# A change to a kernel

A Trainium2 kernel in raw Bass. Each change is traced through the code before it is run; then its result is given, and at the end why.

## The inputs

From the reference program:

~~~python
D_MODEL = 1024
BATCH = 1
SEQ = 256
DEPTH = 2
MEM_LEN = 256
HEAD_DIM = 64
LRU_WIDTH = 256
LRU_BLOCKS = 4
LRU_BLOCK = LRU_WIDTH // LRU_BLOCKS
CONV_WIDTH = 4
LRU_C = 8.0
FOX_HEADS = 8
FOX_WIDTH = FOX_HEADS * HEAD_DIM
RET_HEADS = 4
RET_WIDTH = RET_HEADS * HEAD_DIM
MIX_WIDTH = LRU_WIDTH + FOX_WIDTH + RET_WIDTH
SPLIT_SIZES = (LRU_WIDTH, LRU_WIDTH, FOX_WIDTH, FOX_WIDTH, FOX_WIDTH, FOX_HEADS, RET_WIDTH, RET_WIDTH, RET_WIDTH, RET_WIDTH)
IN_WIDTH = sum(SPLIT_SIZES)
CROSS_HEADS = 4
CROSS_HEAD_DIM = D_MODEL // CROSS_HEADS
D_FF = ((8 * D_MODEL + 3 * 256 - 1) // (3 * 256)) * 256
Q_BLOCK = 128
RET_CHUNK = 128
ROPE_THETA = 10000.0
EPS = 1e-6
DEPTH_2 = 1
D_MIX = D_MODEL
N_HEADS = 8
N_KV_HEADS = 2
D_ATTN = N_HEADS * HEAD_DIM
D_KV = N_KV_HEADS * HEAD_DIM
WINDOW = 128
BLOCK = 128
D_GMLP = D_MIX - D_ATTN
CHUNK = 128
N_GMLP_GROUPS = 8
GMLP_GROUP_DIM = D_GMLP // N_GMLP_GROUPS
D_IN = D_ATTN + 2 * D_KV + 2 * D_GMLP
N_EXPERTS = 16
CAPACITY_FACTOR = 2
def setup_inputs(seed=0):
    out = dict(first_inputs(seed))
    for name, value in second_inputs(seed + 1).items():
        if name != "x":
            out[name + "_2"] = value
    return out
def setup_inputs(seed=0):
    import zlib
    import numpy as np
    out = dict(_drawn_inputs(seed))
    spreads = {}
    factors = {'b_rg': 8.0,
     'b_ig': 8.0,
     'post_ffn_g': 3.208,
     'b_ada_2': 6.329,
     'norm_pre_mix_2': 3.564,
     'norm_post_mix_2': 4.075,
     'sink_2': 64.0,
     'sgu_ln_g_2': 21.609,
     'sgu_ln_b_2': 200.0,
     'b_s_2': 5.673,
     'norm_out_attn_2': 5.071,
     'norm_out_gmlp_2': 5.338,
     'norm_post_ffn_2': 4.462}
    for name, (base, spread) in spreads.items():
        noise = np.random.default_rng([zlib.crc32(name.encode()), seed]).standard_normal(out[name].shape)
        drawn = base * np.exp(spread * noise) if base else spread * noise
        out[name] = __import__('jax').numpy.asarray(drawn.astype(out[name].dtype))
    for name, factor in factors.items():
        out[name] = (out[name] * factor).astype(out[name].dtype)
    return out
~~~

## The kernel

This version passes the check below. Parts that the changes do not touch are left out, as marked.

~~~python
from contextlib import ExitStack
import math
import numpy as np
import concourse.bass as bass
from concourse import mybir
F32 = mybir.dt.float32
I32 = mybir.dt.int32
F32R = mybir.dt.float32r
ALU = mybir.AluOpType
ACT = mybir.ActivationFunctionType
AX = mybir.AxisListType
EPS = 1e-6
# ... lines 13 to 35 left out
        own = np.where(diff >= 0, np.exp(gamma[h] * np.maximum(diff, 0)), 0.0) / 8
# ... lines 37 to 55 left out
    def up(self, family, *key, by=1):
        n = self.count[family] = self.count.get(family, 0) + by
        assert ((family, *key) not in self.value) if self.first else self.value[(family, *key)] == (family, n), (family, key)
        self.value[(family, *key)] = (family, n)
        return self.sem(family), by
    def step(self, family):
        self.count[family] = self.count.get(family, 0) + 1
        return self.sem(family), 1
# ... lines 64 to 67 left out
    def at(self, *name):
        family, n = self.value.get(name, (name[0], 1)) if self.first else self.value[name]
        return self.sem(family), n
# ... lines 71 to 75 left out
class Banks:
    def __init__(self):
        self.uses, self.reset = {}, None
        self.begin()
    def begin(self):
        self.next, self.held, self.n = 0, {}, [0] * 4
    def take(self, name, hold):
        i = self.next % 4
        while i in self.held.values():
            i = (i + 1) % 4
        self.next = i + 1
        self.n[i] += 1
        self.uses[name] = (i, self.n[i])
        if hold:
            self.held[name] = i
        return i, self.n[i]
    def give(self, name, i):
        self.n[i] += 1
        self.uses[name] = (i, self.n[i])
# ... lines 95 to 113 left out
    def step(self, n=1):
        for _ in range(n):
            for jobs in self.lanes:
                if jobs:
                    try:
                        next(jobs[0])
                    except StopIteration:
                        jobs.pop(0)
# ... lines 122 to 128 left out
def two(ap):
    return ap.rearrange("p (a b) -> p a b", a=2)
def part(pair, *ix):
    return [x[ix] for x in pair]
def memory(nc, ctx):
    M = Memory()
    def sb(name, shape, dt=F32, at=ctx):
        return at.enter_context(nc.sbuf_tensor(name, shape, dt))
    M.PS = ctx.enter_context(nc.psum_tensor("PS", [128, 8, 512], F32))
    C1, N1 = sb("C1", [128, NCONST + 512 + 3584]), sb("N1", [128, 4096])
    M.CST, M.AD = C1[:, 0:NCONST], [C1[:, NCONST + 256 * i:NCONST + 256 + 256 * i] for i in range(2)]
    J1 = C1[:, NCONST + 512:NCONST + 512 + 3584]
    M.ID = M.CST[:, 0:128]
    M.XN, M.GA = (N1[:, 2048 * i:2048 * i + 2048].rearrange("p (a b) -> p a b", a=2) for i in range(2))
    M.PP = [J1[:, 512 * i:512 + 512 * i] for i in range(3)]
    M.PQ = [J1[:, 1536 + 512 * i:2048 + 512 * i] for i in range(2)]
    M.JK = J1[:, 2560:3584]
    M.DG, M.D2, M.D3 = (M.JK[:, 256 * i:256 * i + 256] for i in range(1, 4))
    M.TEMP = [M.D2, M.D3, M.JK[:, 0:256]]
    M.SQ = M.JK[:, 256:768]
    M.PT = sb("PT", [128, PC["n"]])
    M.X = sb("X", [128, 2, 1024])
    M.WR = sb("WR", [128, 8, 16])
    M.T = sb("T", [128, 288])
    M.CSN = sb("CSN", [128, 4, 32])
    M.WF = sb("WF", [128, 8, 8])
    M.ONE = sb("ONE", [128, 8], F32R)
    M.FH, M.FL = (sb(n, [128, 64], F32R)[:, 0:64].rearrange("p (a b) -> p a b", a=8) for n in ("FH", "FL"))
    with ExitStack() as first:
        M.S = sb("S", [128, 10240], F32, first)
        M.BD = sb("BD", [128, 4, 128], F32, first)
        M.MEM = [sb(n, [128, 8, 256], F32R, first) for n in ("MEMh", "MEMl")]
        M.HT = [sb(n, [128, 8, 256], F32R, first) for n in ("HTh", "HTl")]
        M.W = sb("W", [128, 2048 * NW], F32, first)
        M.WH = [sb(f"WH{i}", [128, 2048], F32R, first) for i in range(2)]
        M.WL = [sb(f"WL{i}", [128, 2048], F32R, first) for i in range(2)]
        M.MX = [sb(n, [128, 8, 256], F32R, first) for n in ("MXh", "MXl")]
    M.XS = sb("XS", [128, 8, 512])
    M.XP = [sb(f"XP{i}", [128, 2, 1024], F32R) for i in range(2)]
    M.SEL = sb("SEL", [128, 2, 512], F32R)
    sb("under", [128, 1024])
    WB = sb("WB", [128, BIG * 5])
    M.SLG = sb("SLG", [128, 2, 512])
    M.HF = N1[:, 0:2048].rearrange("p (a b) -> p a b", a=8)
    M.YA = N1[:, 0:2048].rearrange("p (a b) -> p a b", a=2)
    M.W1 = N1[:, 2048:3072].rearrange("p (a b) -> p a b", a=4)
    M.PLACE = [(10240 + BIG * i, 10240 + BIG * i + BIG) for i in range(5)]
    M.PLACE.insert(1, None)
    M.BIG = [WB[:, BIG * i:BIG * i + BIG] for i in range(5)]
# ... lines 178 to 183 left out
    M.GB = view(9216, 1024)
    M.NSQ = (view(7168, 1024), view(8192, 1024))
    M.QT, M.KT, M.V = view(0, 4, 256), view(1024, 4, 256), view(2048, 2, 512)
    M.XC, M.LY = view(3072, 2, 256), view(3584, 2, 256)
    M.A1, M.A2, M.A3, M.A4 = (view(4096 + 512 * i, 2, 256) for i in range(4))
    M.LX = view(5120, 2, 259)
    M.RQ, M.RK, M.RV, M.RG = (view(6144 + 512 * i, 2, 256) for i in range(4))
    M.QR, M.KR, M.S1 = view(8192, 2, 256), view(8704, 2, 256), view(9216, 2, 256)
    M.R1, M.R2 = (v.rearrange("p (t h f) -> p t h f", t=2, h=4) for v in (M.DG, M.D2))
    M.ZF = [v[0:8, :] for v in (M.DG, M.D2, M.D3, M.JK[:, 0:256])]
    M.CC, M.CN = [M.MX[0][0:8, 6 + i, :] for i in range(2)], [M.MX[1][0:8, 6 + i, :] for i in range(2)]
    M.ANG = M.S[:, 9216:9280].rearrange("p (t f) -> p t f", t=2)
    M.TURNS = M.S[:, 9280:9344].rearrange("p (t f) -> p t f", t=2)
    M.REST = M.S[:, 9344:9472].rearrange("p (s t f) -> p s t f", s=2, t=2)
    M.CQ, M.TMP = view(0, 8, 256), view(0, 2, 1024)
    M.CV, M.CK = M.XN, N1[:, 2048:4096].rearrange("p (a b) -> p a b", a=8)
    M.A = [view(512 * i, 2, 256) for i in range(2)]
    M.AW = [view(3072 + 2048 * i, 8, 256) for i in range(2)]
    M.K2, M.V2 = view(1024, 2, 256), view(1536, 2, 128)
    M.VG, M.UG = view(1792, 2, 512), view(2816, 2, 512)
    M.G1, M.G2 = view(3840, 2, 512), view(4864, 2, 512)
    M.WS, M.LN = view(5888, 8, 128), view(6912, 2, 512)
    M.AT, M.GM = view(7936, 2, 512), view(8960, 2, 512)
    M.HD = [view(4096 + 704 * i, 704) for i in range(2)]
    M.HH = [view(5504 + 704 * i, 22, 32) for i in range(2)]
    M.SG = [view(6912 + 256 * i, 256) for i in range(2)]
    M.R4 = two(M.D3)
    M.DN = [view(8192 + 1024 * i, 2, 512) for i in range(2)]
    M.small, at = {}, 0
# ... lines 213 to 217 left out
        M.small[name] = M.T[:, at:at + n]
        at += n
    return M
def tensor_program(e, C):
    up, at, same, M = C.sig.up, C.sig.at, C.sig.same, C.M
    PS, HT, MX, MEM, X, S = M.PS, M.HT, M.MX, M.MEM, M.X, M.S
# ... lines 224 to 226 left out
    def take(name, hold=False):
        i, k = C.banks.take(name, hold)
        if k > 1:
            e.wait_ge(C.sig.sem(f"bank{i}"), k - 1)
        return PS[:, 4 + i, :]
    def free(*use):
        return C.free(use)
    def drop(name):
        C.banks.held.pop(name)
    def mm(o, l, r, start, stop):
        return e.matmul(o, l, r, start=start, stop=stop, skip_group_check=True)
# ... lines 238 to 247 left out
    def proj_t(name, l, n, src, to, off=0, norm=None):
        m, u = unit(name, l, "cols", n, off)
        ps = two(take(to, hold=True))
        for j in range(2):
            for k in range(8):
                if norm and j == 0 and k % 2 == 0:
                    e.wait_ge(*at("biased_low", k + 1) if norm == ("mix2",) else free("turn", norm, k))
# ... lines 255 to 261 left out
    def proj_r(name, l, n, src, to, off=0):
        m, u = unit(name, l, "cols", n, off)
        ps = two(take(to, hold=True))
# ... lines 265 to 271 left out
        drop(to)
        same(("full", *to), ("unit", m))
    def y_unit(name, l, n, src, y, of=None, start=False, last=False):
        m, u = unit(name, l, "rows", n)
        for t in range(2):
            for h in range(2):
                for k in range(2):
                    if start and k == 0 and of:
                        e.wait_ge(*at("yfree", *of, t, h))
                    ins = mm3(PS[:, 2 * t + h, :], part(src, slice(None), k, slice(128 * t, 128 * t + 128)),
                              part(u, slice(None), k, slice(512 * h, 512 * h + 512)), start and k == 0, last and k == 1)
                if last and not (t and h):
                    ins.then_inc(*up("yfull", *y, t, h))
# ... lines 285 to 287 left out
        if last:
            same(("yfull", *y, 1, 1), ("unit", m))
            same(("y", *y), ("unit", m))
        return m
    def out_unit(name, l, n, y, **kw):
        return y_unit(name, l, n, part(MX, slice(None), slice(2 * n, 2 * n + 2)), y, **kw)
    def turning(name, srcs, chunks, by=None, eighths=False):
        for k0 in range(0, chunks, 2):
            ps = two(take(("turn", name, k0)))
            for k in range(2):
                for t in range(2):
                    o, i = ps[:, k, 128 * t:128 * t + 128], srcs[t][:, 128 * (k0 + k):128 * (k0 + k) + 128]
                    if eighths:
                        i = srcs[t].rearrange("p (q k) -> p k q", k=8)[:, k0 + k, :]
                    ins = e.transpose(o, i, M.ID) if by is None else mm(o, i, by[:, 128 * t:128 * t + 128], True, True)
            ins.then_inc(*up("full", "turn", name, k0))
# ... lines 304 to 314 stand in the diff
        else:
# ... lines 316 to 329 stand in the diff
        fill(layer, *units[-1])
        beside.finish(nrm)
    def ada_sum(i):
        n = ADA[i]
        sec, j = n // 4, n % 4
        ps, acc, ones = take(("ada", n)), M.AD[i % 2], M.CST[:, C_ONES:C_ONES + 128]
        e.wait_ge(*at("ada_acc", n))
        if sec in (2, 5):
            ins = mm(ps[:, 0:256], ones, acc, True, True)
        elif sec in (3, 4):
            for k in range(8):
                ins = mm(ps[32 * j:32 * j + 32, k:k + 1], acc.rearrange("p (q k) -> p k q", k=8)[:, k, :], ones[:, 0:1], True, True)
        else:
            for k in range(2):
                ins = mm(ps[:, k:k + 1], acc[:, 128 * k:128 * k + 128], ones[:, 0:1], True, True)
        ins.then_inc(*up("ada_sum", n))
    def mixer(l):
        def forget():
            yield
            e.wait_ge(*at("forget_split", l))
            ps = take(("fz", l))
            for k in range(8):
                ins = mm3(ps[0:8, 0:256], (M.FH[:, k, :], M.FL[:, k, :]), part(HT, slice(None), k), k == 0, k == 7)
# ... lines 353 to 357 left out
        def parameters():
            for _ in range(8):
                yield
        def recurrence():
            for _ in range(4):
# ... lines 363 to 407 left out
        def values(h):
# ... lines 409 to 414 left out
            mm(ps[po:po + 64, 128:256], M.V[:, 1, 64 * h:64 * h + 64], Q[:, 256:384], False, True).then_inc(*up("pv", l, h))
# ... lines 416 to 424 left out
        def ret_s(h):
            c, po = h // 2, 64 * (h % 2)
            ps = take(("rs", l, h))
            if h == 0:
                e.wait_ge(*free("turn", ("tq", l), 0))
                e.wait_ge(*free("turn", ("tk", l), 0))
            mm(ps[:, 0:256], M.KR[po:po + 64, c, 0:128], M.QR[po:po + 64, c, :], True, True)
            mm(ps[:, 256:384], M.KR[po:po + 64, c, 128:256], M.QR[po:po + 64, c, 128:256], True, True).then_inc(
                *up("full", "rs", l, h))
        def ret_v(h):
            P = M.PP[(12 * l + 8 + h) % 3]
            e.wait_ge(*free("rs", l, h))
# ... lines 437 to 442 left out
            mm(o1, P[:, 256:384], v1, False, True).then_inc(*up("ret", l, h))
# ... lines 444 to 463 left out
        if l == 0:
            beside.finish(memory)
            e.wait_ge(*free("turn", ("mem",), 6))
# ... lines 467 to 470 left out
        for w, src in (("tq", M.RQ), ("tk", M.RK)):
# ... lines 472 to 497 left out
        e.wait_ge(*free("turn", ("ret", l), 0))
# ... lines 499 to 581 left out
    def second():
# ... lines 583 to 586 left out
        ps = take(("kv2",))
# ... lines 588 to 604 left out
        def turned(h):
# ... lines 606 to 608 left out
            for m in range(2):
                for t in range(2):
                    ins = e.transpose(ps[:, 256 * m + 128 * t:256 * m + 128 * t + 128],
                                      P[:, 256 * t + 128 * m:256 * t + 128 * m + 128], M.ID)
            ins.then_inc(*up("full", "p2", h))
        def values(h):
            Q = M.PQ[h % 2]
            ps = take(("o2", h))
            e.wait_ge(*free("p2", h))
            for t in range(2):
                for m in range(2):
                    ins = mm(ps[:, 64 * t:64 * t + 64], Q[:, 256 * m + 128 * t:256 * m + 128 * t + 128],
# ... lines 621 to 631 left out
        heads = attention()
        for j, (name, n) in enumerate((("v", 0), ("v", 1), ("u", 0), ("u", 1))):
            proj_r("w_in_2", 0, (5, 6, 3, 4)[j], HT, (name + "g", n))
            if j == 0:
                beside.add(heads)
        for t in range(2):
            ps = take(("sgu", t))
            if t == 0:
                e.wait_ge(*at("ws"))
            e.wait_ge(*at("vn", t))
            for g in range(8):
# ... lines 643 to 656 stand in the diff
        e.wait_ge(*free("turn", ("at",), 0))
        e.wait_ge(*free("turn", ("at",), 2))
        out_unit("w_out_2", 0, 0, y)
        out_unit("w_out_2", 0, 1, y, last=True)
    second()
    pre_norm(("exp",), eighths=True)
    ps = take(("lg",))
    e.wait_ge(*free("turn", ("exp",), 6))
    e.wait_ge(*free("turn", ("exp",), 4))
    e.wait_ge(*at("wr"))
    for t in range(2):
        for k in range(8):
            ins = mm(ps[:, 16 * t:16 * t + 16], M.HF[:, k, 128 * t:128 * t + 128], M.WR[:, k, :], k == 0, k == 7)
    ins.then_inc(*up("full", "lg"))
    aff = M.small["aff"]
    ps = take(("aff_t",))
    e.wait_ge(*at("aff"))
    for t in range(2):
        ins = e.transpose(ps[0:16, 128 * t:128 * t + 128], aff[:, 16 * t:16 * t + 16], M.ID)
    ins.then_inc(*up("full", "aff_t"))
    ps = take(("pos_t",))
    e.wait_ge(*at("pos"))
    for t in range(2):
        ins = e.transpose(ps[:, 16 * t:16 * t + 16], M.W1[0:16, 3, 128 * t:128 * t + 128], M.ID[0:16, 0:16])
    ins.then_inc(*up("full", "pos_t"))
    def gather(k):
        ps = take(("xs", k))
        if k == 0:
            e.wait_ge(*free("pos_t"))
            e.wait_ge(*at("xp"))
        for t in range(2):
            for j in range(2):
                ins = mm(ps, M.XP[j][:, t, :].rearrange("p (q k) -> p k q", k=8)[:, k, :], M.SEL[:, t, :], t == j == 0, t == j == 1)
        ins.then_inc(*up("full", "xs", k))
    C.loads = 0
# ... lines 692 to 706 left out
        ps = spare(("sg", ex))
# ... lines 708 to 711 left out
    def scatter(ex, hf):
        e.wait_ge(*at(f"dn{hf}", ex))
        e.wait_ge(*free("sg", ex))
        for t in range(2):
            ps = spare(("scat", ex, hf, t)) if ex < 15 else PS[:, 2 * hf + t, :]
            mm(ps, M.SG[ex % 2][:, 128 * t:128 * t + 128], M.DN[ex % 2][:, hf, :], True, True).then_inc(
                *up("full", "scat", ex, hf, t))
    def down(ex, i):
# ... lines 720 to 723 left out
        for hf in range(2):
            if i == 0:
                if ex:
                    e.wait_ge(*at(f"dn{hf}", ex - 1))
                else:
                    e.wait_ge(C.sig.sem(f"bank{hf}"), C.banks.n[hf])
# ... lines 730 to 772 left out
def scalar_program(e, C):
    up, at, M, K = C.sig.up, C.sig.at, C.M, C.M.small
    PS, HT, MX, MEM, X = M.PS, M.HT, M.MX, M.MEM, M.X
    beside = Beside()
    step, now, free, freed = C.sig.step, C.sig.now, C.free, C.freed
# ... lines 778 to 783 left out
    def high(m):
# ... lines 785 to 787 left out
        e.activation(M.WH[m % 2][:, :], M.W[:, 2048 * (m % NW):2048 * (m % NW) + 2048], ACT.Copy).then_inc(*up("high", m))
# ... lines 789 to 798 left out
        nonlocal here
        ahead()
        here += 1
        if between:
            between(*args)
        beside.step(2)
    def full(*use):
        e.wait_ge(*at("full", *use))
        i, _ = C.banks.uses[use]
        return PS[:, 4 + i, :]
    def squares(name, src, junk, ready):
# ... lines 810 to 816 stand in the diff
            ps = two(full("turn", name, k0))
            for k in (k0, k0 + 1):
                g = 1.0 if gain is None else gain[:, k:k + 1]
                e.activation(dst[0][:, first + k, :], ps[:, k - k0, :], ACT.Identity, scale=g).then_inc(*up("hi", name, k))
            yield
    def norming(name, gain, ready, src=X, dst=HT, junk=M.NSQ):
        squares(name, src, junk, ready)
        yield
        yield from turning(name, dst, 0, 8, gain)
    def run_all(job):
        for _ in job:
            pass
    def post_squares(y, src=None):
        for t in range(2):
            for h in range(2):
                e.wait_ge(*at("yfull", *y, t, h))
# ... lines 833 to 839 stand in the diff
            e.activation(M.CK[:, 2 * n:2 * n + 2, :], two(full("k", l, n)), ACT.Copy).then_inc(*freed("k", l, n))
        else:
            e.activation(M.CV[:, :, 256 * n:256 * n + 256], two(full("v", l, n)), ACT.Copy).then_inc(*freed("v", l, n))
    def norm_after(place, nrm, layer):
        units = FILL[place]
        if len(units) < 2:
            early()
            next(nrm)
            for u in units:
                unit()
                fill_out(layer, *u)
            run_all(nrm)
            return
        unit()
        next(nrm)
# ... lines 855 to 858 left out
        beside.add(nrm)
        unit()
        fill_out(layer, *units[-1])
        beside.finish(nrm)
    def parameters():
# ... lines 864 to 867 left out
        e.activation(K["sp2"], K["sp2"], ACT.Exp, scale=-1.0).then_inc(*up("sp_exp"))
# ... lines 869 to 873 left out
        e.activation(K["cs"], par("c", 0, 8), ACT.Tanh, scale=0.5).then_inc(*up("c_tanh"))
# ... lines 875 to 881 left out
    def mixer(l):
        ZF = M.ZF
        def forget():
            e.wait_ge(*at("wf", l))
            e.activation(M.FH, M.WF[:, :, :], ACT.Copy).then_inc(*up("forget_high", l))
# ... lines 887 to 890 left out
            e.activation(ZF[1], ZF[1], ACT.Exp, scale=-1.0).then_inc(*up("f_exp", l))
# ... lines 892 to 899 left out
            e.activation(M.CC[0], ZF[0], ACT.Copy).then_inc(*up("f_high", l))
            yield
        def recurrence():
# ... lines 903 to 905 left out
            e.activation(t1, flat(M.LY), ACT.Square).then_inc(*up("ly_sq", l))
            yield
            e.wait_ge(*at("ly_poly", l))
            e.activation(t2, t1, ACT.Tanh, scale=float(np.sqrt(2 / np.pi))).then_inc(*up("ly_tanh", l))
# ... lines 910 to 920 left out
            e.activation(t2, flat(M.A3), ACT.Tanh, scale=-1.0).then_inc(*up("a_tanh", l))
# ... lines 922 to 930 left out
            e.activation(MX[0][:, 0:2, :], M.A2, ACT.Copy).then_inc(*up("lru_high", l))
        def q_out(n):
            e.activation(M.QT[:, 2 * n:2 * n + 2, :], two(full("q", l, n)), ACT.Copy, scale=0.125).then_inc(*freed("q", l, n))
        def k_out(n):
            e.activation(M.KT[:, 2 * n:2 * n + 2, :], two(full("kk", l, n)), ACT.Copy).then_inc(*freed("kk", l, n))
        def v_out(n):
            e.activation(M.V[:, :, 256 * n:256 * n + 256], two(full("vv", l, n)), ACT.Copy).then_inc(*freed("vv", l, n))
        unit()
        unit()
        e.activation(M.LY, two(full("ly", l)), ACT.Copy).then_inc(*freed("ly", l))
# ... lines 941 to 952 left out
        def scores(h):
# ... lines 954 to 958 left out
            ins.then_inc(*up("exp", l, h))
        def turned(h):
# ... lines 961 to 963 left out
            e.activation(M.PQ[h % 2][:, 0:384], ps[:, 0:384], ACT.Copy).then_inc(*freed("pt", l, h))
        def values(h):
            if h % 2:
                e.wait_ge(*at("pv", l, h))
                i, _ = C.banks.uses[("o", l, h // 2)]
                e.activation(MX[0][:, 2 + h // 2, :], PS[:, 4 + i, 0:256], ACT.Copy).then_inc(*up("o_high", l, h // 2))
# ... lines 970 to 976 left out
        def retained():
            e.wait_ge(*free("ry", l))
            e.activation(flat(M.A4), flat(M.A3), ACT.Square).then_inc(*up("ret_sq", l))
# ... lines 980 to 989 left out
        e.activation(M.S1, two(full("rq", l)), ACT.Copy).then_inc(*freed("rq", l))
        unit(heads, 4)
        e.activation(M.QR, two(full("rk", l)), ACT.Copy).then_inc(*freed("rk", l))
        unit(heads, 5)
        e.activation(M.RV, two(full("rv", l)), ACT.Copy).then_inc(*freed("rv", l))
        unit(heads, 6)
        ps = two(full("rg", l))
        e.wait_ge(*at("rot", l, 0, 1))
        e.activation(M.S1, ps, ACT.Tanh, scale=0.5).then_inc(*up("rg_tanh", l))
# ... lines 999 to 1016 left out
    def cross(l):
        def query(n):
            unit()
            e.activation(M.CQ[:, 2 * n:2 * n + 2, :], two(full("cq", l, n)), ACT.Copy, scale=1.0 / 16).then_inc(*freed("cq", l, n))
        def scores(h):
# ... lines 1022 to 1026 left out
            for t in range(2):
                c = 2 * h + t
                ins = e.activation(P[:, 256 * t:256 * t + 256], ps[:, t, :], ACT.Exp, bias=K["nmx"][:, c:c + 1],
                                   accum_out=K["sms"][:, c:c + 1])
            ins.then_inc(*freed("cs", l, h))
        def turned(h):
# ... lines 1033 to 1035 left out
            e.activation(M.PQ[h % 2], ps, ACT.Copy).then_inc(*freed("cp", l, h))
        def values(h):
# ... lines 1038 to 1040 left out
            e.activation(MX[0][:, 2 * h:2 * h + 2, :], ps, ACT.Copy).then_inc(*up("co_high", l, h))
# ... lines 1042 to 1055 left out
    def ffn(l):
        for n in range(11):
# ... lines 1058 to 1063 left out
            e.activation(flat(A), flat(g), ACT.Tanh, scale=0.5).then_inc(*up("f_tanh", l, n))
# ... lines 1065 to 1071 left out
            e.activation(MX[0][:, 2 * i:2 * i + 2, :], A, ACT.Copy).then_inc(*up("f_hi", l, n))
# ... lines 1073 to 1075 left out
    e.activation(K["warm"], K["zero"], ACT.Square).then_inc(*step("act_step"))
    nrm = norming(("mix", 0), par("pre_mix0", 0, 8), ("x",))
# ... lines 1078 to 1095 left out
    def second():
        nonlocal here
        squares(("mix2",), X, M.NSQ, ("x", "ffn", 1))
        for k0 in range(0, 8, 2):
            for k in (k0, k0 + 1):
                e.wait_ge(*free("turn", ("mix2",), k0))
                e.activation(HT[0][:, k, :], M.TEMP[k % 3], ACT.Copy).then_inc(*up("hi", ("mix2",), k))
        for n in range(2):
            unit()
            e.activation(M.QT[:, 2 * n:2 * n + 2, :], two(full("q2", n)), ACT.Copy, scale=0.125).then_inc(*freed("q2", n))
        ahead()
        here += 1
        ps = full("kv2")
        e.wait_ge(*at("k2"))
        e.activation(M.V2, two(ps[:, 256:512]), ACT.Copy).then_inc(*freed("kv2"))
# ... lines 1111 to 1118 left out
        def turned(h):
# ... lines 1120 to 1122 left out
            e.activation(M.PQ[h % 2], ps, ACT.Copy).then_inc(*freed("p2", h))
# ... lines 1124 to 1131 left out
        for name, dst in (("v", M.VG), ("u", M.UG)):
            for n in range(2):
# ... lines 1134 to 1136 left out
                y = dst[:, :, 256 * n:256 * n + 256]
                t1, t2 = M.G1[:, :, 256 * n:256 * n + 256], M.G2[:, :, 256 * n:256 * n + 256]
                e.activation(y, two(full(name + "g", n)), ACT.Copy).then_inc(*freed(name + "g", n))
# ... lines 1140 to 1142 left out
                e.activation(t1, y, ACT.Square).then_inc(*up("gelu_sq", name, n))
                e.wait_ge(*at("gelu_poly", name, n))
                e.activation(t2, t1, ACT.Tanh, scale=float(np.sqrt(2 / np.pi))).then_inc(*up("gelu_tanh", name, n))
        e.wait_ge(*at("gated2", 0))
        e.activation(M.XN[:, 0, 0:512], M.GM[:, 0, :], ACT.Square, accum_out=K["ss4"][:, 0:1]).then_inc(*up("gm_sq"))
        beside.finish(heads)
        run_all(turning(("gm",), MX, 4, 4, par("nog2", 0, 4)))
        e.wait_ge(*free("o2", 7))
        e.activation(M.XN[:, 0, 0:512], M.AT[:, 0, :], ACT.Square, accum_out=K["ss4"][:, 0:1]).then_inc(*up("at_sq"))
        unit()
        run_all(turning(("at",), MX, 0, 4, par("noa2", 0, 4)))
        unit()
        unit()
        unit()
# ... lines 1157 to 1171 stand in the diff
        ins = e.activation(K["aff"][:, 16 * t:16 * t + 16], ps[:, 16 * t:16 * t + 16], ACT.Exp, bias=K["amx"][:, t:t + 1],
                           accum_out=K["asm"][:, t:t + 1])
    ins.then_inc(*freed("lg"))
    for k in range(0, 8, 2):
        e.activation(M.XS[:, k, :], full("xs", k), ACT.Identity, scale=K["gs"][:, 8 + k:9 + k],
                     bias=K["MT"][:, 16 + k:17 + k]).then_inc(*freed("xs", k))
    for ex in range(16):
        ps = full("sg", ex)
        if ex >= 2:
            e.wait_ge(*at("full", "scat", ex - 2, 1, 1))
        e.activation(M.SG[ex % 2], ps[:, 0:256], ACT.Copy).then_inc(*freed("sg", ex))
# ... lines 1183 to 1185 left out
        for hf in range(2):
            e.activation(M.HD[ex % 2][:, 352 * hf:352 * hf + 352], PS[:, hf, 0:352], ACT.Tanh, scale=0.5).then_inc(
                *up("h_tanh", ex, hf))
        e.wait_ge(*at("down4", ex, 0))
        e.activation(M.DN[ex % 2][:, 0, :], PS[:, 4, :], ACT.Copy).then_inc(*up("dn0", ex))
    post_squares(("moe",), M.YA)
def vector_program(e, C):
    up, at, M, K = C.sig.up, C.sig.at, C.M, C.M.small
    PS, HT, MX, MEM, X = M.PS, M.HT, M.MX, M.MEM, M.X
# ... lines 1195 to 1202 left out
    def step():
        return C.sig.step("dve_step")
    def own():
        e.wait_ge(*now("dve_step"))
    def ts(o, i, s1, s2, o1, o2=None):
        return e.tensor_scalar(o, i, s1, None, o1) if o2 is None else e.tensor_scalar(o, i, s1, s2, o1, o2)
    def stt(o, a, s, b, o1, o2):
        return e.scalar_tensor_tensor(out=o, in0=a, scalar=s, in1=b, op0=o1, op1=o2)
    def low(m):
        i = m % 2
        e.wait_ge(*at("high", m))
        e.tensor_tensor(M.WL[i][:, :], M.W[:, 2048 * (m % NW):2048 * (m % NW) + 2048], M.WH[i][:, :].bitcast(F32),
                        ALU.subtract).then_inc(*up("low", m))
# ... lines 1216 to 1220 left out
    def unit(between=None, *args):
        nonlocal here
        ahead()
        here += 1
        if between:
            between(*args)
        beside.step(2)
    def full(*use):
        e.wait_ge(*at("full", *use))
        i, _ = C.banks.uses[use]
# ... lines 1231 to 1244 stand in the diff
        diagonal(name, dg, K["rs"])
    def turning(name, dst, first, chunks, gain):
        for k0 in range(0, chunks, 2):
            ps = two(full("turn", name, k0))
            e.wait_ge(*at("hi", name, k0 + 1))
            for k in (k0, k0 + 1):
                g = 1.0 if gain is None else gain[:, k:k + 1]
                ins = stt(dst[1][:, first + k, :], ps[:, k - k0, :], g, dst[0][:, first + k, :].bitcast(F32), ALU.mult, ALU.subtract)
            ins.then_inc(*freed("turn", name, k0))
            yield
    def norming(name, gain, dst=HT, dg=M.DG):
        norm_head(name, dg)
        yield
        yield from turning(name, dst, 0, 8, gain)
    def run_all(job):
        for _ in job:
# ... lines 1261 to 1272 stand in the diff
                e.wait_ge(*at("yfree", *y, t, h))
                stt(X[:, t, c], tmp[:, t, c], K["rs2"][:, t:t + 1], X[:, t, c], ALU.mult, ALU.add).then_inc(*up("x", *y, t, h))
    def modulation(i):
        acc, w = M.AD[i % 2], M.AW[i % 2]
        e.wait_ge(*at(f"aw{i % 2}", i))
        if i > 1:
            e.wait_ge(*at("ada_sum", ADA[i - 2]))
        if i == 0:
            e.wait_ge(*at("cs"))
        ts(acc, w[:, 0, :], K["cs"][:, 0:1], None, ALU.mult).then_inc(*step())
        for k in range(1, 8):
# ... lines 1284 to 1286 left out
            stt(acc, w[:, k, :], K["cs"][:, k:k + 1], acc, ALU.mult, ALU.add).then_inc(*(up("ada_acc", ADA[i]) if k == 7 else step()))
        yield
    def ada_sum(i):
        n = ADA[i]
        e.wait_ge(*at("ada_sum", n))
        i, _ = C.banks.uses[("ada", n)]
        ps, sec, j = PS[:, 4 + i, :], n // 4, n % 4
# ... lines 1294 to 1303 left out
        stt(o, i, 1.0 if sec in (1, 4) else 0.0, b, ALU.add, ALU.add).then_inc(*freed("ada", n))
# ... lines 1305 to 1314 left out
        for _ in units[1:-1]:
# ... lines 1316 to 1319 left out
    def parameters():
# ... lines 1321 to 1329 left out
        e.tensor_tensor(K["sp5"], K["sp2"], K["sp5"], ALU.subtract).then_inc(*step())
# ... lines 1331 to 1344 left out
        stt(K["cs"], K["cs"], 1.0, par("c", 0, 8), ALU.add, ALU.mult).then_inc(*step())
# ... lines 1346 to 1357 left out
        turn = 2 * np.pi
# ... lines 1359 to 1364 left out
        for s in range(2):
            r = M.REST[:, s]
            ts(n_, p_, float(1 / turn), 0.25 * (1 - s), ALU.mult, ALU.add).then_inc(*step())
# ... lines 1368 to 1373 left out
            stt(r, n_, -c1, p_, ALU.mult, ALU.add).then_inc(*step())
            own()
            stt(r, n_, -c2, r, ALU.mult, ALU.add).then_inc(*step())
            own()
            stt(r, n_, -c3, r, ALU.mult, ALU.add).then_inc(*step())
# ... lines 1379 to 1383 left out
    def mixer(l):
        ZF = M.ZF
        def forget():
            e.wait_ge(*at("forget_high", l))
            e.tensor_tensor(M.FL, M.WF[:, :, :], M.FH.bitcast(F32), ALU.subtract).then_inc(*up("forget_split", l))
# ... lines 1389 to 1399 left out
            e.tensor_tensor(ZF[2], ZF[1], ZF[2], ALU.subtract).then_inc(*step())
# ... lines 1401 to 1403 left out
            stt(ZF[2], ZF[0], 0.0, ZF[3], ALU.min, ALU.subtract).then_inc(*step())
# ... lines 1405 to 1408 left out
            e.tensor_tensor(M.CC[1], ZF[0], M.CC[0].bitcast(F32), ALU.subtract).then_inc(*step())
# ... lines 1410 to 1413 left out
            e.tensor_copy(M.ONE[0:8, :], M.ID[0:8, 0:8]).then_inc(*up("forget", l))
        def recurrence():
            e.wait_ge(*free("lx", l))
            for c in range(2):
# ... lines 1418 to 1420 left out
                for j in range(3):
                    own()
                    stt(o, M.LX[:, c, j:j + 256], w[j], o, ALU.mult, ALU.add).then_inc(*(step() if c == 0 or j < 2 else up("conv", l)))
# ... lines 1424 to 1432 left out
            stt(y, t2, 1.0, y, ALU.add, ALU.mult).then_inc(*up("ly_gelu", l))
# ... lines 1434 to 1443 left out
            stt(flat(M.A4), flat(M.A4), 1.0, flat(M.XC), ALU.add, ALU.mult).then_inc(*step())
# ... lines 1445 to 1448 left out
            stt(flat(M.A3), flat(M.A3), 1.0, flat(M.A2), ALU.add, ALU.mult).then_inc(*up("a_sq", l))
            yield
            e.wait_ge(*at("a_root", l))
            stt(flat(M.A4), flat(M.A4), 0.5, flat(M.A3), ALU.mult, ALU.mult).then_inc(*step())
# ... lines 1453 to 1458 left out
            stt(flat(M.A2), flat(M.A2), 0.5, flat(M.LY), ALU.mult, ALU.mult).then_inc(*up("lru_out", l))
            e.wait_ge(*at("lru_high", l))
            e.tensor_tensor(MX[1][:, 0:2, :], M.A2, MX[0][:, 0:2, :].bitcast(F32), ALU.subtract).then_inc(*up("lru", l))
        unit()
        ps = two(full("lx", l))
# ... lines 1464 to 1471 left out
        for _ in range(3):
# ... lines 1473 to 1485 left out
        def probabilities(h):
            P, col = M.PP[(12 * l + h) % 3], 2 * h
            e.wait_ge(*at("exp", l, h))
# ... lines 1489 to 1493 left out
        def values(h):
            if h % 2:
                c = h // 2
                i, _ = C.banks.uses[("o", l, c)]
                e.wait_ge(*at("o_high", l, c))
                e.tensor_tensor(MX[1][:, 2 + c, :], PS[:, 4 + i, 0:256], MX[0][:, 2 + c, :].bitcast(F32), ALU.subtract).then_inc(
# ... lines 1500 to 1518 left out
        def retained():
            i, _ = C.banks.uses[("ry", l)]
# ... lines 1521 to 1530 left out
            e.tensor_reduce(K["s82"], groups(M.A4), AX.X, ALU.add).then_inc(*step())
            own()
            ts(K["s83"], K["s82"], 1.0 / 64, EPS, ALU.mult, ALU.add).then_inc(*up("ret_var", l))
# ... lines 1534 to 1538 left out
            stt(flat(M.A3), flat(M.A3), 0.5, flat(M.RG), ALU.mult, ALU.mult).then_inc(*up("gated", l))
# ... lines 1540 to 1543 left out
        ps = two(full("rg", l))
        e.wait_ge(*at("rg_tanh", l))
        stt(flat(M.RG), flat(M.S1), 1.0, flat(ps), ALU.add, ALU.mult).then_inc(*freed("rg", l))
# ... lines 1547 to 1549 left out
        for w, dst in (("tq", M.QR), ("tk", M.KR)):
# ... lines 1551 to 1553 left out
            ins.then_inc(*freed("turn", (w, l), 0))
# ... lines 1555 to 1569 left out
    def cross(l):
        def scores(h):
            P, col = M.PP[h % 3], 2 * h
            ps = two(full("cs", l, h))
            e.tensor_reduce(K["mxx"][:, col:col + 2], ps, AX.X, ALU.max).then_inc(*step())
# ... lines 1575 to 1583 left out
        def values(h):
            ps = two(full("co", l, h))
            e.wait_ge(*at("co_high", l, h))
            e.tensor_tensor(MX[1][:, 2 * h:2 * h + 2, :], ps, MX[0][:, 2 * h:2 * h + 2, :].bitcast(F32), ALU.subtract).then_inc(
# ... lines 1588 to 1600 left out
    def ffn(l):
        for n in range(11):
# ... lines 1603 to 1612 left out
            stt(flat(A), flat(A), 1.0, g, ALU.add, ALU.mult).then_inc(*freed("g", l, n))
# ... lines 1614 to 1618 left out
            stt(flat(A), flat(A), 0.5, u, ALU.mult, ALU.mult).then_inc(*freed("u", l, n))
            e.wait_ge(*at("f_hi", l, n))
            e.tensor_tensor(MX[1][:, 2 * i:2 * i + 2, :], A, MX[0][:, 2 * i:2 * i + 2, :].bitcast(F32), ALU.subtract).then_inc(
# ... lines 1622 to 1628 left out
    nrm = norming(("mix", 0), par("pre_mix0", 0, 8))
# ... lines 1630 to 1649 left out
    def second():
# ... lines 1651 to 1656 left out
        for k0 in range(0, 8, 2):
# ... lines 1658 to 1662 left out
            ins.then_inc(*freed("turn", ("mix2",), k0))
            for k in (k0, k0 + 1):
                e.wait_ge(*at("hi", ("mix2",), k))
                e.tensor_tensor(HT[1][:, k, :], M.TEMP[k % 3], HT[0][:, k, :].bitcast(F32), ALU.subtract).then_inc(*up("biased_low", k))
# ... lines 1667 to 1672 left out
        ps = full("kv2")
# ... lines 1674 to 1677 left out
        def scores(h):
# ... lines 1679 to 1682 left out
            stt(P, M.CST[:, C_DIST:C_DIST + 512], float(2.0 ** -(h + 1)), ps, ALU.mult, ALU.add).then_inc(*freed("s2", h))
            e.wait_ge(*free("s2", h))
            e.tensor_reduce(K["mxx"][:, col:col + 2], two(P), AX.X, ALU.max).then_inc(*step())
# ... lines 1686 to 1705 left out
        for name, dst in (("v", M.VG), ("u", M.UG)):
            for n in range(2):
# ... lines 1708 to 1717 left out
                stt(y, t2, 1.0, y, ALU.add, ALU.mult).then_inc(*up("gelu", name, n))
# ... lines 1719 to 1728 left out
            ts(K["ms"], K["mv"][:, 1:4:2], 0.25, EPS, ALU.mult, ALU.add).then_inc(*up("ln_ms"))
            e.wait_ge(*at("ln_rs"))
            ts(K["rs"], K["rs"], 0.5, None, ALU.mult).then_inc(*step())
            own()
            for t in range(2):
                v = M.VG[:, t, :]
                ts(v, v, K["mv"][:, 2 * t:2 * t + 1], K["rs"][:, t:t + 1], ALU.subtract, ALU.mult).then_inc(*up("ln_c", t))
        for t in range(2):
# ... lines 1737 to 1742 left out
            stt(o, o, 0.5, M.UG[:, t, :], ALU.mult, ALU.mult).then_inc(*up("gated2", t))
        def half_head(name, src, square, rs, dst):
            e.tensor_tensor_reduce(M.XN[:, 1, 0:512], src[:, 1, :], src[:, 1, :], 1.0, 0.0, ALU.mult, ALU.add,
                                   K["ss4"][:, 2:3]).then_inc(*step())
            own()
            ts(K["ms"][:, 1:2], K["ss4"][:, 2:3], 1.0 / 512, EPS, ALU.mult, ALU.add).then_inc(*up("ms", name, 1))
            e.wait_ge(*at(square))
            ts(K["ms"][:, 0:1], K["ss4"][:, 0:1], 1.0 / 512, EPS, ALU.mult, ALU.add).then_inc(*up("ms", name, 0))
            diagonal(name, dst, rs)
        e.wait_ge(*at("gated2", 1))
        half_head(("gm",), M.GM, "gm_sq", K["rs2"], M.DG)
        beside.finish(heads)
        run_all(turning(("gm",), MX, 4, 4, par("nog2", 0, 4)))
        e.wait_ge(*free("o2", 7))
        half_head(("at",), M.AT, "at_sq", K["rs"], M.D2)
        unit()
        run_all(turning(("at",), MX, 0, 4, par("noa2", 0, 4)))
        unit()
        unit()
        unit()
        e.wait_ge(*at("ga_mix"))
# ... lines 1764 to 1778 stand in the diff
    ts(K["amx"], K["amx"], -1.0, None, ALU.mult).then_inc(*up("amx"))
    e.wait_ge(*free("lg"))
    e.reciprocal(K["asm"], K["asm"]).then_inc(*step())
    own()
    for t in range(2):
        ins = ts(K["aff"][:, 16 * t:16 * t + 16], K["aff"][:, 16 * t:16 * t + 16], K["asm"][:, t:t + 1], None, ALU.mult)
    ins.then_inc(*up("aff"))
    wk, m8, msk, pos = M.W1[0:16, 0, :], M.W1[0:16, 1, 0:8], M.W1[0:16, 2, :], M.W1[0:16, 3, :]
    e.tensor_copy(wk, full("aff_t")[0:16, 0:256]).then_inc(*freed("aff_t"))
    e.wait_ge(*free("aff_t"))
    for _ in range(4):
# ... lines 1790 to 1798 left out
    ps = full("pos_t")
    sel, slg = ([v[:, t, :].rearrange("p (e c) -> p e c", e=16) for t in range(2)] for v in (M.SEL, M.SLG))
    for t in range(2):
        ins = e.tensor_tensor(sel[t], ps[:, 16 * t:16 * t + 16].unsqueeze(2).broadcast_to([128, 16, 32]),
                              M.CST[:, C_IOTA:C_IOTA + 32].unsqueeze(1).broadcast_to([128, 16, 32]), ALU.is_equal)
# ... lines 1804 to 1806 left out
        ins = e.tensor_tensor(slg[t], sel[t].bitcast(F32), K["aff"][:, 16 * t:16 * t + 16].unsqueeze(2).broadcast_to([128, 16, 32]),
                              ALU.mult)
# ... lines 1809 to 1813 left out
    for ex in range(16):
        e2 = ex % 2
        for hf in range(2):
            o, g, u = M.HD[e2][:, 352 * hf:352 * hf + 352], PS[:, hf, 0:352], PS[:, 2 + hf, 0:352]
            e.wait_ge(*at("h_tanh", ex, hf))
            stt(o, o, 1.0, g, ALU.add, ALU.mult).then_inc(*up("gate", ex, hf))
            e.wait_ge(*at("gate", ex, hf))
            e.wait_ge(*at("gu", ex, 1))
            stt(o, o, 0.5, u, ALU.mult, ALU.mult).then_inc(*up("hidden", ex, hf))
# ... lines 1823 to 1826 left out
        for hf in range(2):
            if hf:
                e.wait_ge(*at("down4", ex, 1))
                e.tensor_copy(M.DN[e2][:, 1, :], PS[:, 5, :]).then_inc(*up("dn1", ex))
            for t in range(2):
                o = M.YA[:, t, 512 * hf:512 * hf + 512]
                e.wait_ge(*at("full", "scat", ex, hf, t))
                if ex < 15:
                    i, _ = C.banks.uses[("scat", ex, hf, t)]
# ... lines 1836 to 1847 left out
def gpsimd_program(e, C):
    up, at, M, K, D = C.sig.up, C.sig.at, C.M, C.M.small, C.D
# ... lines 1850 to 1852 left out
    def rstd(name, rs=K["rs"]):
        for t in range(2):
            e.wait_ge(*at("ms", name, t))
            power(rs[:, t:t + 1], K["ms"][:, t:t + 1], 1).then_inc(*up("rstd", name, t))
    def post_rstd(y):
        for t in range(2):
            e.wait_ge(*at("pms", *y, t))
            power(K["rs2"][:, t:t + 1], K["ms"][:, t:t + 1], 1).then_inc(*up("prs", *y, t))
# ... lines 1861 to 1866 left out
    for l in range(2):
        rstd(("mix", l))
        e.wait_ge(*free("turn", ("mix", l), 6))
# ... lines 1870 to 1883 left out
        for n, (raw, res) in enumerate(((M.S1, M.RQ), (M.QR, M.RK))):
            x, o = (v.rearrange("p t (h s f) -> p t h s f", h=4, s=2) for v in (raw, res))
            e.wait_ge(*free("rk" if n else "rq", l))
            for s in range(2):
# ... lines 1888 to 1892 left out
                e.tensor_tensor(o[:, :, :, s], M.R1, M.R2, ALU.add if s else ALU.subtract).then_inc(*up("rot", l, n, s))
        e.wait_ge(*at("ret_var", l))
        power(K["s84"], K["s83"], 8).then_inc(*up("ret_rstd", l))
        e.wait_ge(*free("turn", ("ret", l), 0))
# ... lines 1897 to 1919 left out
    power(K["rs"], K["ms"], 2).then_inc(*up("ln_rs"))
# ... lines 1921 to 1942 left out
def sync_program(e, C, out):
    up, at, same, M, K, D = C.sig.up, C.sig.at, C.sig.same, C.M, C.M.small, C.D
    units = C.units.all
    def load_unit(m):
        name, l, kind, n, off = units[m]
        w, a = D[name][l], 8
        src = w[:, 256 * n + off:256 * n + off + 256] if kind == "cols" else w[256 * n:256 * n + 256, :]
# ... lines 1950 to 1953 left out
        e.dma_start(M.W[:, 2048 * (m % NW):2048 * (m % NW) + 2048].rearrange("p (a b) -> p a b", a=a),
                    src.rearrange("(k p) n -> p k n", p=128)).then_inc(*up(f"w{m % NW}", m, by=16))
# ... lines 1956 to 1960 left out
    for t in range(2):
        e.dma_start(M.X[:, t, :], D["x"][0, 128 * t:128 * t + 128, :]).then_inc(*up(f"x{t}", by=16))
# ... lines 1963 to 2008 left out
    for t in range(2):
        for h in range(2):
            e.wait_ge(*at("x", "moe", t, h))
        e.dma_start(out[0, 128 * t:128 * t + 128, :], M.X[:, t, :]).then_inc(*up("out", t, by=16))
    e.wait_ge(*at("out", 1))
class Shared:
# ... lines 2015 to 2017 left out
    def free(self, *use):
        use = use[0] if len(use) == 1 and isinstance(use[0], tuple) else use
        i, k = self.banks.uses[use]
        return self.sig.sem(f"bank{i}"), k
    def freed(self, *use):
        i, _ = self.banks.uses[use]
        return self.sig.sem(f"bank{i}"), 1
def program(nc, D, out):
    with ExitStack() as ctx:
        C = Shared(memory(nc, ctx), D, Signals(nc, ctx))
# ... lines 2028 to 2036 left out
        def _(e):
            tensor_program(e, C)
        @block.scalar
        def _(e):
            scalar_program(e, C)
        @block.vector
        def _(e):
            vector_program(e, C)
        @block.gpsimd
        def _(e):
            gpsimd_program(e, C)
        @block.sync
        def _(e):
# ... lines 2050 to 2054 left out
def layout(inputs):
# ... lines 2056 to 2058 left out
    def eighths(a):
# ... lines 2060 to 2088 left out
~~~

## The check

Each version is built for the chip and then run in the instruction-level simulator with its race detector on. The run must end, and the outputs must be finite and agree with the reference within bounds. A version can fail by a data race, a semaphore race, a deadlock, NaN or inf, wrong values, a read of memory that it has not written, or a refusal by the build. The simulator fills memory that was never written with NaN and refuses most reads of bytes that still belong to an earlier tile. The race detector takes semaphore waits and drains, with what follows from them, as order. Queue order serves between TensorE's matmuls and transposes, except in the row-tile case below; on another engine it does not order a compute instruction's write after an earlier compute instruction's read, whatever the distance. It also counts as data races, when nothing orders them, two engines on one PSUM bank and 32-partition quadrant, reads included; two matmuls from different row tiles of one tiling mode into one bank and quadrant; and two Pool instructions in which different Q7 cores both read or both write the same 16 partitions, the cores being counted from each operand's start partition. A wait on an engine's compute instruction covers its earlier compute instructions. Most reads of SBUF or PSUM bytes last written under another tensor's name are refused, padding included.

## Change 1, to the kernel above

~~~diff
--- before.py
+++ after.py
@@ -304,11 +304,22 @@
             yield
     def norming(name, src=X, dg=M.DG, eighths=False):
         yield
-        e.wait_ge(*at("diag", name))
+        e.wait_ge(*at("diag", name, 1))
         yield from turning(name, [src[:, 0, :], src[:, 1, :]], 8, dg, eighths)
     def pre_norm(name, eighths=False):
-        for _ in norming(name, eighths=eighths):
-            pass
+        for t in range(2):
+            e.wait_ge(*at("diag", name, t))
+            for k0 in range(0, 8, 2):
+                use = ("turn", name, k0)
+                if t == 0:
+                    take(use, hold=True)
+                ps = two(PS[:, 4 + C.banks.uses[use][0], :])
+                for k in range(k0, k0 + 2):
+                    i = X[:, t, :].rearrange("p (q k) -> p k q", k=8)[:, k, :] if eighths else X[:, t, 128 * k:128 * k + 128]
+                    ins = mm(ps[:, k - k0, 128 * t:128 * t + 128], i, M.DG[:, 128 * t:128 * t + 128], True, True)
+                if t:
+                    ins.then_inc(*up("full", *use))
+                    drop(use)
     def fill(l, kind, n):
         if kind == "k":
             proj_t("w_ck", l, n, MEM, ("k", l, n))
@@ -316,14 +327,13 @@
             proj_r("w_cv", l, n, MEM, ("v", l, n))
     def norm_after(place, name, layer):
         units = FILL[place]
-        nrm = norming(name)
-        next(nrm)
         if len(units) < 2:
             for u in units:
                 fill(layer, *u)
-            for _ in nrm:
-                pass
+            pre_norm(name)
             return
+        nrm = norming(name)
+        next(nrm)
         for u in units[:-1]:
             fill(layer, *u)
         beside.add(nrm)
@@ -643,14 +653,14 @@
                 ins = mm(ps[:, 64 * g:64 * g + 64], M.WS[:, g, :], M.VG[:, t, 64 * g:64 * g + 64], True, True)
             ins.then_inc(*up("full", "sgu", t))
         beside.finish(heads)
-        e.wait_ge(*at("diag", ("gm",)))
+        e.wait_ge(*at("diag", ("gm",), 1))
         for _ in turning(("gm",), [M.GM[:, 0, :], M.GM[:, 1, :]], 4, M.DG):
             pass
         y = ("mix2",)
         e.wait_ge(*free("turn", ("gm",), 0))
         e.wait_ge(*free("turn", ("gm",), 2))
         out_unit("w_out_2", 0, 2, y, of=("ffn", 1), start=True)
-        e.wait_ge(*at("diag", ("at",)))
+        e.wait_ge(*at("diag", ("at",), 1))
         for _ in turning(("at",), [M.AT[:, 0, :], M.AT[:, 1, :]], 4, M.D2):
             pass
         out_unit("w_out_2", 0, 3, y)
@@ -810,7 +820,7 @@
         for t in range(2):
             for h in range(2):
                 e.wait_ge(*at(*ready, t, h))
-                e.activation(junk[t][:, 512 * h:512 * h + 512], src[:, t, 512 * h:512 * h + 512], ACT.Square,
+                e.activation(junk[t][:, 512 * h:512 * h + 512], src[:, t, 512 * h:512 * h + 512], ACT.Square, scale=1.0 / 32,
                              accum_out=K["ss4"][:, 2 * t + h:2 * t + h + 1]).then_inc(*up("sq", name, t, h))
     def turning(name, dst, first, chunks, gain):
         for k0 in range(0, chunks, 2):
@@ -833,7 +843,7 @@
                 if t or h:
                     e.wait_ge(*at("ysq", *y, *((t, 0) if h else (0, 1))))
                 i = PS[:, 2 * t + h, :] if src is None else src[:, t, 512 * h:512 * h + 512]
-                e.activation(M.SQ, i, ACT.Square, accum_out=K["ss4"][:, 2 * t + h:2 * t + h + 1]).then_inc(
+                e.activation(M.SQ, i, ACT.Square, scale=1.0 / 32, accum_out=K["ss4"][:, 2 * t + h:2 * t + h + 1]).then_inc(
                     *up("ysq", *y, t, h))
     def fill_out(l, kind, n):
         if kind == "k":
@@ -1157,15 +1167,15 @@
         post_squares(("mix2",))
     second()
     squares(("exp",), X, M.NSQ, ("x", "mix2"))
-    for t in range(2):
-        e.wait_ge(*at("rstd", ("exp",), t))
-        e.activation(M.XP[0][:, t, :], X[:, t, :], ACT.Copy, scale=K["rs"][:, t:t + 1]).then_inc(*up("xp_high", t))
     for k0 in (2, 6):
         ps = two(full("turn", ("exp",), k0))
         for k in (k0, k0 + 1):
             ins = e.activation(M.HF[:, k, :], ps[:, k - k0, :], ACT.Identity, scale=K["gs"][:, 8 + k:9 + k],
                                bias=K["MT"][:, 16 + k:17 + k])
         ins.then_inc(*freed("turn", ("exp",), k0))
+    for t in range(2):
+        e.wait_ge(*at("rstd", ("exp",), t))
+        e.activation(M.XP[0][:, t, :], X[:, t, :], ACT.Copy, scale=K["rs"][:, t:t + 1]).then_inc(*up("xp_high", t))
     ps = full("lg")
     e.wait_ge(*at("amx"))
     for t in range(2):
@@ -1231,14 +1241,13 @@
         return PS[:, 4 + i, :]
     def diagonal(name, dst, rs):
         for t in range(2):
+            c = slice(128 * t, 128 * t + 128)
             e.wait_ge(*at("rstd", name, t))
-        ts(dst[:, 0:128], M.ID, rs[:, 0:1], None, ALU.mult)
-        ts(dst[:, 128:256], M.ID, rs[:, 1:2], None, ALU.mult).then_inc(*up("diag", name))
+            ts(dst[:, c], M.ID, rs[:, t:t + 1], None, ALU.mult).then_inc(*up("diag", name, t))
     def mean_square(name, ready, t, out):
         e.wait_ge(*ready)
-        e.tensor_tensor(K["ms"][:, t:t + 1], K["ss4"][:, 2 * t:2 * t + 1], K["ss4"][:, 2 * t + 1:2 * t + 2], ALU.add).then_inc(*step())
-        own()
-        ts(K["ms"][:, t:t + 1], K["ms"][:, t:t + 1], 1.0 / 1024, EPS, ALU.mult, ALU.add).then_inc(*up(out, *name, t))
+        stt(K["ms"][:, t:t + 1], K["ss4"][:, 2 * t:2 * t + 1], EPS, K["ss4"][:, 2 * t + 1:2 * t + 2], ALU.add, ALU.add).then_inc(
+            *up(out, *name, t))
     def norm_head(name, dg=M.DG):
         for t in range(2):
             mean_square((name,), at("sq", name, t, 1), t, "ms")
@@ -1261,12 +1270,13 @@
             pass
     def post_norm(y, gain, src=None, tmp=M.TMP):
         for t in range(2):
-            mean_square(y, at("ysq", *y, t, 1), t, "pms")
             for h in range(2):
                 c = slice(512 * h, 512 * h + 512)
                 i = PS[:, 2 * t + h, :] if src is None else src[:, t, c]
                 g = gain[:, c]
+                e.wait_ge(*at("yfull", *y, t, h))
                 e.tensor_tensor(tmp[:, t, c], i, g, ALU.mult).then_inc(*up("yfree", *y, t, h))
+            mean_square(y, at("ysq", *y, t, 1), t, "pms")
             e.wait_ge(*at("prs", *y, t))
             for h in range(2):
                 c = slice(512 * h, 512 * h + 512)
@@ -1764,15 +1774,15 @@
         post_norm(("mix2",), M.GA[:, 0, :])
     second()
     norm_head(("exp",))
-    for t in range(2):
-        e.wait_ge(*at("xp_high", t))
-        ins = stt(M.XP[1][:, t, :], X[:, t, :], K["rs"][:, t:t + 1], M.XP[0][:, t, :].bitcast(F32), ALU.mult, ALU.subtract)
-    ins.then_inc(*up("xp"))
     for k0 in (0, 4):
         ps = two(full("turn", ("exp",), k0))
         for k in (k0, k0 + 1):
             ins = ts(M.HF[:, k, :], ps[:, k - k0, :], K["gs"][:, 8 + k:9 + k], K["MT"][:, 16 + k:17 + k], ALU.mult, ALU.add)
         ins.then_inc(*freed("turn", ("exp",), k0))
+    for t in range(2):
+        e.wait_ge(*at("xp_high", t))
+        ins = stt(M.XP[1][:, t, :], X[:, t, :], K["rs"][:, t:t + 1], M.XP[0][:, t, :].bitcast(F32), ALU.mult, ALU.subtract)
+    ins.then_inc(*up("xp"))
     lg = full("lg")[:, 0:32].rearrange("p (t e) -> p t e", t=2)
     e.tensor_reduce(K["amx"], lg, AX.X, ALU.max).then_inc(*step())
     own()
~~~

### Trace

1. The hunks in order.
 - `norming` on TensorE: waits `diag(name, 1)`.
 - `pre_norm`: two passes over t, four banks of PS[4..7] held, DG halves, X halves.
 - `norm_after`: the short-fill places call `pre_norm`.
 - `second` on TensorE: the waits for `gm` and `at` take the index 1.
 - `squares` and `post_squares`: `scale=1.0 / 32`, into ss4.
 - ScalarE: the `exp` evictions into HF move before the XP[0] copies.
 - `diagonal`: one instruction and one `up` per t.
 - `mean_square`: one `stt` in place of an add, an own wait and a `ts`.
 - `post_norm`: the gain multiplies wait for `yfull` and come before `mean_square`.
 - VectorE: the `exp` evictions move before XP[1].

2. Diagonal indices. `up("diag", name, t)` runs for t=0 and t=1, and `at("diag", name, 1)` covers both, since t=1 is the later increment on the same engine. `pre_norm` at t=0 reads only `M.DG[:, 0:128]`, and at t=1 only `M.DG[:, 128:256]`. The `gm`, `at` and `norming` waits all ask for index 1. Any other user of `diag` is in left-out lines. The printed ones match.

3. Does `pre_norm` run out of banks? `take` searches i while i is held. With nothing else held, k0=0,2,4,6 takes four different banks, for example 4,5,6,7. At t=1 each is dropped after its `full` increment. No fifth take occurs in between. `proj_r` drops its own bank before returning. The count n[i] rises once per use, and each `turn` use still has one `freed`. Whether another holder is open at one of the left-out call sites is not visible. In `norm_after` the fills precede `pre_norm`, and ScalarE evicts each fill with `fill_out` before it runs the norm, so the takes can be satisfied.

4. Are the partial writes of `pre_norm` safe? At t=0 columns 0:128 and 256:384 of a bank are written, and at t=1 columns 128:256 and 384:512. Each matmul has `start=True, stop=True`. The Trainium skill's PSUM page says that `first_mm` clears bits over the bank and not data, so the t=0 results remain. No reader arrives before `full`, which comes after the last t=1 matmul. Operand shapes: X chunk [128,128], DG half [128,128], output [128,128]. The product is X.T times a diagonal, as `turning` computes.

5. Is X ready for the t=0 matmuls? `diag(name,0)` follows `rstd(name,0)`, which follows `ms(name,0)`, which waits `sq(name,0,1)`. The squares of t=0 waited for `x(...,0,0)` and `x(...,0,1)`. Only X[:,0,:] is read at t=0. This closes through `e.wait_ge(*at("sq"...))` inside `mean_square`.

6. Does the earlier write of DG[:,0:128] collide with M.SQ, which is `M.JK[:, 256:768]` and so contains DG? SQ is written by `post_squares` on ScalarE. The squares of the next norm come later on that same queue, and VectorE has waited for their `sq`, which covers earlier ScalarE instructions. Closed.

7. The arithmetic. Square with scale 1/32 gives x²/1024. Two halves summed plus EPS equals the former sum/1024 + EPS. The new `stt` computes (ss4[2t] + EPS) + ss4[2t+1], from [128,1] SBUF operands and an immediate. ss4[2t] was written before ss4[2t+1] on ScalarE, and the wait on (t,1) covers both. `half_head` keeps 1/512 with its own unscaled squares. The values agree to rounding.

8. The `exp` reorder. ScalarE evicts k0=2 and 6, VectorE k0=0 and 4, each behind `full`. TensorE takes all four banks and fills them without needing XP. The XP[0] copies wait `rstd`, and XP[1] waits `xp_high`. The only printed XP reader on TensorE waits `at("xp")`. ScalarE does not wait on `xp` before `amx`, so there is no cycle.

9. `post_norm`, PSUM side. VectorE now runs, for t=0, h=0: `e.wait_ge(*at("yfull", *y, t, h))`, then `e.tensor_tensor(tmp[:, t, c], i, g, ALU.mult)` with `i = PS[:, 2 * t + h, :]`, bank 0, all 128 partitions. ScalarE's `post_squares` for t=0, h=0 runs `e.wait_ge(*at("yfull", *y, t, h))`, then `e.activation(M.SQ, i, ACT.Square, ...)` with i = PS[:, 0, :]. Is one ordered after the other? The old code began with `mean_square(y, at("ysq", *y, t, 1), ...)`, so that VectorE touched banks 2t and 2t+1 only after both ScalarE reads. That wait now comes after both multiplies.

10. Can another wait supply the order? ScalarE's further waits in that loop are for `ysq`, its own increments: (t,0) for h=1 and (0,1) for t=1, h=0. It never waits `yfree`. VectorE at h=0 has waited only for TensorE. At h=1 it reads bank 1 after `yfull(0,1)`, while ScalarE reads bank 1 after `ysq(0,0)` and the same `yfull`. At t=1 VectorE has waited `ysq(0,1)` in `mean_square` and `prs`, which covers banks 0 and 1 only, so banks 2 and 3 are open again. All four banks are unordered. `post_norm(("mix2",), M.GA[:, 0, :])` has src None, so the path is really taken. The check counts two engines on one bank and quadrant, reads included, and the Trainium skill's PSUM page measures ScalarE-read with VectorE-read as raising the collision error.

11. A consequence. `yfree(t,h)` is raised by the multiply and is what TensorE awaits in `y_unit` before a `start` matmul overwrites PS[:, 2t+h]. It used to imply that ScalarE's squares were finished. With `mean_square` moved, `yfree` alone carries no order on ScalarE's read of the bank. Later waits may supply it in places, and step 10 does not depend on this.

12. The `moe` call. `post_squares(("moe",), M.YA)` reads SBUF, so the rule on PSUM banks does not concern this call. The PSUM bank fault is confined to the PSUM calls.

13. Weighing. The bank, diagonal, scaling and reorder changes hold on the printed lines. The moved multiply leaves ScalarE and VectorE reading the same PSUM bank after one common event, with no edge either way, at every PSUM post-norm. The values themselves would be right. No printed line produces a deadlock or a refusal before that. The forecast is a PSUM bank race at the first `post_norm` whose source is PSUM.

Verdict before the run: it fails with a data race (chance of passing: 4 in 100).

### Result

The version failed with a data race.

~~~text
PsumBankConflict: PSUM bank conflict (core 0): DVE READ(PS) and the earlier Activation READ(PS) both use PSUM bank 0, partitions 0-31, and nothing orders them: the earlier instruction is Activation instruction #112 and engine DVE is only synchronized with Activation instructions through #111.
Prior Instruction I-10899 : ACT Activation wait:S[s_yfull]>=1 out=[dt.float32@C1_set+5952:[[6720, 128], [1, 512]], dt.float32@T_set+3:[[288, 128], [1, 1]]] in=[dt.float32@PS_set:[[4096, 128], [1, 512]], 0, 0.03125, 0] func=ActivationFunctionType.Square  update:S[s_ysq]++1
Current Instruction I-12453 : DVE TensorTensor wait:S[s_yfull]>=1 out=[dt.float32@S_set:[[10240, 128], [1, 512]]] in=[dt.float32@PS_set:[[4096, 128], [1, 512]], dt.float32@S_set+9216:[[10240, 128], [1, 512]]] op=AluOpType.mult  update:S[s_yfree]++1
~~~

## Trying a fix

Steps 9 and 10 found it: in `post_norm`, DVE TensorTensor I-12453 and Activation Square I-10899 each wait only on `s_yfull` and read bank 0. A repair must order each multiply after that bank's square; `ysq(t,h)` does so without restoring the wait for both halves.

~~~diff
--- before.py
+++ after.py
@@ -1275,5 +1275,5 @@
                 i = PS[:, 2 * t + h, :] if src is None else src[:, t, c]
                 g = gain[:, c]
-                e.wait_ge(*at("yfull", *y, t, h))
+                e.wait_ge(*at("ysq", *y, t, h))
                 e.tensor_tensor(tmp[:, t, c], i, g, ALU.mult).then_inc(*up("yfree", *y, t, h))
             mean_square(y, at("ysq", *y, t, 1), t, "pms")
~~~

Each square waits `yfull(t,h)` itself, so `ysq(t,h)` orders the multiply after TensorE and after ScalarE's read of that bank, and `yfree` again implies both reads. ScalarE waits for its preceding `ysq` before each later one, so the additional counts stay ordered. No cycle arises, because `post_squares` needs no multiply. What remains is a hidden fault in the bank-holding `pre_norm`, the halved diagonal or the `exp` reorder, whose callers are partly left out. Chance of passing: 85 in 100.

The patched version passed the check.

The run confirms that waiting for each bank's square removes the conflict and that no other fault shows in the simulator; the patched version was not run on a chip. The patch cures the fault and keeps the multiplies ahead of `mean_square`. It also puts the `moe` multiplies after the squares of the same slices; the `post_norm` call for `moe` stands in left-out lines.

"A repair must order each multiply after that bank's square" is too strong: the reverse order would also part the reads, if TensorE's release of the bank then came from the square. "without restoring the wait for both halves" holds only for h=0: the second multiply waits `ysq(t,1)`, the wait that stood before both multiplies in the old code. "needs no multiply" holds for the multiplies of the same call; `yfull` can depend on an earlier call's `yfree` through `y_unit`, which makes no cycle. "before each later one" holds only within a call (`if t or h:`).

## Why change 1 failed

The check decides the case: accesses by two engines to one PSUM bank and 32-partition quadrant, with nothing ordering them, are a race, reads included. Before the change, `mean_square(y, at("ysq", *y, t, 1), t, "pms")` stood ahead of both multiplies and put them after both squares of that t.

The Trainium skill's PSUM page agrees: ScalarE-read with VectorE-read on one bank and quadrant raised `PSUM_COLLISION` in 20 of 20 executes of a test built to make the two streams overlap, and colliding readers mostly get wrong data. A chip is likely harmed too (not run).

The trace in hindsight. Steps 9 and 10 decided it, and they hold. The message confirms bank 0 and the two instructions; the claim for the other three banks follows from the same loop. One clause of step 3 is loose: in the short-fill branch of `norm_after`, ScalarE runs the norm's squares at `next(nrm)` before `fill_out`, and only the turning's evictions come after it; the takes can still be satisfied. Step 13's "The values themselves would be right" holds for the arithmetic only: on a chip, reads that collide mostly return wrong data.

Step 11's second exposure, `yfree` no longer covering ScalarE's read, is absent from the patched version, where each `yfree` follows the `ysq` of its bank. That version keeps the held banks, the split diagonal, the 1/32 scale and the `exp` reorder. Its pass bears out the conclusions of steps 2 to 8 in the simulator, for these together and not for each hunk alone, and it answers step 3's open doubt about other bank holders at left-out call sites.

To carry over. When a PSUM access is moved ahead of a wait, check whether that wait also kept another engine's access to the same bank and quadrant apart. Waiting for the same semaphore does not order two engines against each other, and without another order even two reads of one PSUM bank and quadrant are a race. A "buffer free" signal raised by one reader may stop covering the other.
